# A change to a kernel

A Trainium2 kernel in Tile for eight cores. Each change is traced through the code before it is run; then its result is given, and at the end why.

## The inputs

From the reference program:

~~~python
D_MODEL = 1024
BATCH = 1
SEQ = 1024
DEPTH = 1
CHUNK = 64
HEAD_DIM = 64
A_HEADS = 8
A_KV_HEADS = 2
A_GROUP = A_HEADS // A_KV_HEADS
A_WINDOW = 128
A_WINDOW_CHUNKS = A_WINDOW // CHUNK
B_HEADS = 4
Q_BLOCK = 128
C_WIDTH = 512
CONV_WIDTH = 3
D_FF = -(-8 * D_MODEL // (3 * 256)) * 256
A_WIDTH = A_HEADS * HEAD_DIM
B_WIDTH = B_HEADS * 2 * HEAD_DIM
N_BRANCH = 3
SPLIT_SIZES = (A_HEADS * HEAD_DIM, A_KV_HEADS * HEAD_DIM, A_KV_HEADS * HEAD_DIM,
               B_HEADS * 2 * HEAD_DIM, B_HEADS * 2 * HEAD_DIM, B_HEADS * 2 * HEAD_DIM,
               C_WIDTH, C_WIDTH, C_WIDTH)
SPLIT_POINTS = tuple(int(v) for v in np.cumsum(SPLIT_SIZES)[:-1])
IN_WIDTH = sum(SPLIT_SIZES)
ALPHA = (2 * DEPTH) ** 0.25
BETA = (8 * DEPTH) ** -0.25
NEG = -1e30
EPS = 1e-5
kernel_name = 'hybrid_chunk_causal_encoder'
_drawn_inputs = setup_float32
def setup_float32(seed: int = 0) -> dict:
    key = jax.random.key(0)
    ks = jax.random.split(key, 20)
    f32 = jnp.float32
    nrm = lambda k, shape, scale: jax.random.normal(k, shape, f32) * scale
    return {
        'x': nrm(ks[0], (BATCH, SEQ, D_MODEL), 1.0),
        'w_in': nrm(ks[1], (DEPTH, D_MODEL, IN_WIDTH), D_MODEL ** -0.5),
        'sink': nrm(ks[2], (DEPTH, A_HEADS), 0.5),
        'lam_q1': nrm(ks[3], (DEPTH, HEAD_DIM), 0.1),
        'lam_k1': nrm(ks[4], (DEPTH, HEAD_DIM), 0.1),
        'lam_q2': nrm(ks[5], (DEPTH, HEAD_DIM), 0.1),
        'lam_k2': nrm(ks[6], (DEPTH, HEAD_DIM), 0.1),
        'subln_g': 1.0 + nrm(ks[7], (DEPTH, 2 * HEAD_DIM), 0.02),
        'conv_w': nrm(ks[8], (DEPTH, CONV_WIDTH, C_WIDTH), CONV_WIDTH ** -0.5),
        'w_branch': nrm(ks[9], (DEPTH, N_BRANCH, A_WIDTH, D_MODEL), BETA * A_WIDTH ** -0.5),
        'w_gate': nrm(ks[10], (DEPTH, D_MODEL, N_BRANCH * D_MODEL), D_MODEL ** -0.5),
        'b_gate': nrm(ks[11], (DEPTH, N_BRANCH * D_MODEL), 0.01),
        'w_out': nrm(ks[12], (DEPTH, D_MODEL, D_MODEL), BETA * D_MODEL ** -0.5),
        'ln1_g': 1.0 + nrm(ks[13], (DEPTH, D_MODEL), 0.02),
        'ln1_b': nrm(ks[14], (DEPTH, D_MODEL), 0.01),
        'w_ffn_in': nrm(ks[15], (DEPTH, D_MODEL, 2 * D_FF), D_MODEL ** -0.5),
        'w_ffn_down': nrm(ks[16], (DEPTH, D_FF, D_MODEL), BETA * D_FF ** -0.5),
        'ln2_g': 1.0 + nrm(ks[17], (DEPTH, D_MODEL), 0.02),
        'ln2_b': nrm(ks[18], (DEPTH, D_MODEL), 0.01),
    }
def setup_float32(seed=0):
    import zlib
    import numpy as np
    out = dict(_drawn_inputs(seed))
    spreads = {}
    factors = {'sink': 200.0,
     'lam_q1': 8.0,
     'lam_k1': 8.0,
     'lam_q2': 200.0,
     'lam_k2': 5.06,
     'subln_g': 28.799,
     'b_gate': 8.0,
     'ln1_b': 5.487,
     'ln2_g': 23.878,
     'ln2_b': 48.138}
    for name, (base, spread) in spreads.items():
        noise = np.random.default_rng([zlib.crc32(name.encode()), seed]).standard_normal(out[name].shape)
        drawn = base * np.exp(spread * noise) if base else spread * noise
        out[name] = __import__('jax').numpy.asarray(drawn.astype(out[name].dtype))
    for name, factor in factors.items():
        out[name] = (out[name] * factor).astype(out[name].dtype)
    return out
def setup_inputs():
    return {k: jnp.asarray(v).astype(jnp.bfloat16) for k, v in setup_float32(0).items()}
~~~

## The kernel

This version passes the check below. Lines that stand in the diff are not repeated here, as marked.

~~~python
import numpy as np
import ml_dtypes
from contextlib import ExitStack
import concourse.tile as tile
import concourse.bass as bass
from concourse import mybir
bf = mybir.dt.bfloat16
f32 = mybir.dt.float32
ACT = mybir.ActivationFunctionType
ALU = mybir.AluOpType
AX = mybir.AxisListType
G8 = [list(range(8))]
S = 1024
D = 1024
DFF = 2816
ALPHA = 2.0 ** 0.25
NEG = -1e30
EPS = 1e-5
LAMBDA_INIT = 0.2
NG = 11
def input_shard_spec():
    ax = ("core_a", "core_b", "hbm")
    return {
        "w_gate": (None, None, ax),
        "b_gate": (None, ax),
    }
def _consts():
    t = np.arange(S)
    hi = ((t >> 3) << 3).astype(np.float32)
    lo = (t & 7).astype(np.float32)
    aq = np.zeros((8, 64, S), np.float32)
    ak = np.zeros((8, 64, S), np.float32)
    mB = np.zeros((8, 2, 128, 128), np.float32)
    mA = np.zeros((8, 128, 384), np.float32)
    i = np.arange(128)
    for c in range(8):
        sb = 2.0 ** (-2.0 * (c // 2 + 1))
        aq[c, 0] = -sb * hi
        aq[c, 1] = -sb * lo
        aq[c, 2] = 1
        aq[c, 3] = 1
        ak[c, 0] = 1
        ak[c, 1] = 1
        ak[c, 2] = sb * hi
        ak[c, 3] = sb * lo
        ak[c, 32] = 1
        q = i[:, None]
        k = i[None, :]
        m = np.where(k > q, -2 * sb * (k - q), 0.0)
        m = np.where(k // 64 > q // 64, NEG, m)
        mB[c, 0] = m
        mB[c, 1] = m.T
        sa = 2.0 ** (-(c + 1.0))
        j = np.arange(192)[None, :]
        m = -sa * np.abs(q + 64 - j)
        kc = j // 64
        qc = q // 64
        m = np.where((kc == qc) | (kc == qc + 1), m, NEG)
        mA[c, :, 0:192] = m
        kk = i[:, None]
        qq = np.arange(192)[None, :]
        m = -sa * np.abs(qq - kk)
        dc = qq // 64 - kk // 64
        m = np.where((dc == 0) | (dc == 1), m, NEG)
        mA[c, :, 192:384] = m
    b = lambda a: a.astype(ml_dtypes.bfloat16)
    return b(aq), b(ak), b(mB), b(mA), b(np.eye(128))
def kernel(tc, ins, outs):
    nc = tc.nc
    caq, cak, cmB, cmA, cid = _consts()
    d_aq = nc.inline_tensor(caq, "c_aq")
    d_ak = nc.inline_tensor(cak, "c_ak")
    d_mB = nc.inline_tensor(cmB, "c_mb")
    d_mA = nc.inline_tensor(cmA, "c_ma")
    d_id = nc.inline_tensor(cid, "c_id")
    x = ins["x"][0]
    w_in = ins["w_in"][0]
    sp = nc.sync
    pid = sp.partition_id()
    h_id = pid // 2
    kv_id = pid // 4
    out = outs[0][0]
    es = ExitStack()
    pp = es.enter_context(tc.sbuf_pool(name="pp", bufs=1))
    ps = es.enter_context(tc.psum_pool(name="ps", bufs=1))
    _n = [0]
    def big():
        _n[0] += 1
        return ps.tile([128, 1024], f32, tag="big", bufs=2, name=f"big{_n[0]}")
    def b1(shape=(128, 512), dt=f32):
        _n[0] += 1
        return ps.tile(list(shape), dt, tag="b1", bufs=4, name=f"b1_{_n[0]}")
    ident = pp.tile([128, 128], bf, name="ident")
    wr = es.enter_context(tc.sbuf_pool(name="wr", bufs=1))
    wbr = wr.tile([128, 12, 1024], bf, name="wbr", offset=0)
    wo = wr.tile([128, 8, 1024], bf, name="wo", offset=24576)
    x_own = pp.tile([128, 1024], bf, name="x_own")
    sg_r = pp.tile([128, 8, 3, 128], bf, name="sg_r")
    yab_r = pp.tile([128, 8, 192], bf, name="yab_r")
    yc_r = pp.tile([64, 8, 128], bf, name="yc_r")
    NE = 6
    wf = [pp.tile([128, 8, 512], bf, name=f"wf{g}") for g in range(NE)]
    lamv = pp.tile([128, 4, 64], bf, name="lamv")
    lg = pp.tile([128, 8, 4], bf, name="lg")
    sub_g = pp.tile([128, 1], bf, name="sub_g")
    ph1 = ExitStack()
    p1 = ph1.enter_context(tc.sbuf_pool(name="p1", bufs=1))
    sp.dma_start(out=ident[:], in_=d_id[:, :])
# ... lines 109 to 157 stand in the diff
        for i in range(2):
            sp.dma_start(out=dst[:, :, i * 256:(i + 1) * 256],
# ... lines 160 to 169 stand in the diff
    nc.gpsimd.tensor_copy(lgf[:, :, 0:2], lg[:, :, 0:2])
    subf = pp.tile([128, 1], f32, name="subf")
# ... lines 172 to 234 stand in the diff
            t = g * 4 + u
            lo = 64 if t == 0 else 0
            nc.tensor.matmul(sAv[:, u, lo:192], ident[:], mA[:, lo:192], start=True, stop=False)
            nc.tensor.matmul(sAv[:, u, lo:192], qA[0:96, t * 128:(t + 1) * 128],
                             kA[0:96, t * 128 - 64 + lo:t * 128 + 128], start=False, stop=True)
        if g == 0:
            nc.vector.tensor_reduce(rmA[:, 0:1], sAv[:, 0:1, 64:192], AX.X, ALU.max)
# ... lines 242 to 261 stand in the diff
            t = g * 4 + u
            n = 128 if t == 7 else 192
            nc.tensor.matmul(sAv[:, u, 0:n], ident[:], mA[:, 192:192 + n], start=True, stop=False)
            nc.tensor.matmul(sAv[:, u, 0:n], kA[0:97, t * 128:(t + 1) * 128],
                             qA[0:97, t * 128:t * 128 + n], start=False, stop=True)
        if g == 0:
            nc.scalar.activation(PA[:, 0:4, 0:192], sAv[:, :, 0:192], ACT.Exp)
# ... lines 269 to 276 stand in the diff
            nc.tensor.matmul(o[:, u, 0:65], PA[:, t, 0:128], vA[:, t, 0:65], start=True, stop=(t == 0))
            if t > 0:
                nc.tensor.matmul(o[:, u, 0:65], PA[:, t - 1, 128:256], vA[:, t - 1, 0:65], start=False, stop=True)
        nc.vector.tensor_tensor(lA[:, g * 4:g * 4 + 4], o[:, :, 64], esk[:, g * 4:g * 4 + 4], ALU.add)
        nc.vector.reciprocal(lA[:, g * 4:g * 4 + 4], lA[:, g * 4:g * 4 + 4])
        nc.vector.tensor_tensor(yab[:, g * 4:g * 4 + 4, 0:64], o[:, :, 0:64],
# ... lines 283 to 289 stand in the diff
            c1 = min(n, c0 + 512)
            last = c1 == n
            nc.tensor.matmul(sB[:, c0:c1], qB[0:96, t * 128:(t + 1) * 128], kB[0:96, c0:c1], start=True, stop=not last)
# ... lines 293 to 354 stand in the diff
    sq = p2.tile([128, 4, 128], f32, name="sq")
    nc.scalar.activation(sq[:], ob[:], ACT.Square)
    ss = p2.tile([128, 4], f32, name="ss")
    nc.vector.tensor_reduce(ss[:], sq[:], AX.X, ALU.add)
    nc.vector.tensor_scalar(ss[:], ss[:], 1.0 / 128, EPS, ALU.mult, ALU.add)
    nc.gpsimd.tensor_tensor(ss[:], ss[:], mhalf[:], ALU.pow)
    yb = p2.tile([128, 4, 128], bf, name="yb")
    nc.vector.tensor_tensor(yb[:], ob[:], ss[:].unsqueeze(2).broadcast_to([128, 4, 128]), ALU.mult)
    yaT = p2.tile([128, 4, 128], bf, name="yaT")
# ... lines 364 to 442 stand in the diff
        for m in range(4):
            for k in range(8):
                nc.tensor.matmul(pg[:, m, :], wf[g][:, k, m * 128:(m + 1) * 128], x1T[:, k, :], start=(k == 0), stop=(k == 7))
        tt = p2.tile([128, 2, 128], f32, tag="tt", bufs=2, name=f"tt{g}")
        nc.scalar.activation(tt[:], pg[:, 0:2, :], ACT.Tanh, scale=0.5)
# ... lines 448 to 469 stand in the diff
        c2.wait_inc(c2.sems[0], inc, acquire=[yfin[:]])
    sp.dma_start(out=out.rearrange("(r p) d -> p r d", p=128), in_=yfin[:])
    es.close()
~~~

## The check

Each version is built for the chip and then run in the instruction-level simulator with its race detector on. The run must end, and the outputs must be finite and agree with the reference within bounds. A version can fail by a data race, a semaphore race, a deadlock, NaN or inf, wrong values, a read of memory that it has not written, or a refusal by the build. The simulator fills memory that was never written with NaN and refuses most reads of bytes that still belong to an earlier tile. Tile gives a tile its slot at its first write; tiles of one tag take their slots in the order in which the code first writes them, while other ready work may be reordered; a deadlock over slots is found when the kernel is built. The race detector takes semaphore waits and drains, with what follows from them, as order. Queue order serves between TensorE's matmuls and transposes, except in the row-tile case below; on another engine it does not order a compute instruction's write after an earlier compute instruction's read, whatever the distance. It also counts as data races, when nothing orders them, two engines on one PSUM bank and 32-partition quadrant, reads included; two matmuls from different row tiles of one tiling mode into one bank and quadrant; and two Pool instructions in which different Q7 cores both read or both write the same 16 partitions, the cores being counted from each operand's start partition. A wait on an engine's compute instruction covers its earlier compute instructions. Most reads of SBUF or PSUM bytes last written under another tensor's name are refused, padding included.

## Change 1, to the kernel above

~~~diff
--- before.py
+++ after.py
@@ -109,49 +109,54 @@
     xT = p1.tile([128, 8, S], bf, name="xT")
     w1 = p1.tile([128, 8, 128], bf, name="w1")
     w2 = p1.tile([128, 8, 128], bf, name="w2")
-    wv = p1.tile([128, 8, 192], bf, name="wv")
-    wc = p1.tile([128, 8, 192], bf, name="wc")
+    wv = p1.tile([128, 8, 128], bf, name="wv")
+    wcu = p1.tile([128, 8, 128], bf, name="wcu")
+    wcc = p1.tile([128, 8, 128], bf, name="wcc")
     wg = p1.tile([128, 8, 384], bf, name="wg")
-    xr = []
-    for t in range(8):
-        xt = p1.tile([128, 1024], bf, tag="xr", bufs=4, name=f"xr{t}")
-        sp.dma_start(out=xt[:], in_=x[t * 128:(t + 1) * 128, :])
-        xr.append(xt)
-    def wcol(dst, off, n):
-        sp.dma_start(out=dst, in_=w_in[:, bass.ds(off, n)].rearrange("(k p) c -> p k c", p=128))
-    wcol(w1[:, :, 0:64], pid * 64 + 768, 64)
-    wcol(w1[:, :, 64:128], pid * 64, 64)
-    wcol(w2[:, :, 0:64], pid * 64 + 1280, 64)
-    wcol(w2[:, :, 64:128], kv_id * 64 + 512, 64)
-    wcol(wv[:, :, 0:128], h_id * 128 + 1792, 128)
-    wcol(wv[:, :, 128:192], kv_id * 64 + 640, 64)
     qB = p1.tile([128, S], bf, name="qB")
     kB = p1.tile([128, S], bf, name="kB")
     qA = p1.tile([128, S], bf, name="qA")
     kA = p1.tile([128, S], bf, name="kA")
     mB = p1.tile([128, 2, 128], bf, name="mB")
     mA = p1.tile([128, 384], bf, name="mA")
+    xr = [p1.tile([128, 1024], bf, tag="xr", bufs=8, name=f"xr{t}") for t in range(8)]
+    def lx(t):
+        sp.dma_start(out=xr[t][:], in_=x[t * 128:(t + 1) * 128, :])
+    def wcol(dst, off, n):
+        sp.dma_start(out=dst, in_=w_in[:, bass.ds(off, n)].rearrange("(k p) c -> p k c", p=128))
+    for t in range(4):
+        lx(t)
+    wcol(w1[:, :, 0:64], pid * 64 + 768, 64)
+    wcol(w1[:, :, 64:128], pid * 64, 64)
+    lx(4)
+    lx(5)
+    wcol(w2[:, :, 0:64], pid * 64 + 1280, 64)
+    wcol(w2[:, :, 64:128], kv_id * 64 + 512, 64)
+    lx(6)
+    lx(7)
     sp.dma_start(out=qB[64:128, :], in_=d_aq[bass.ds(pid, 1), :, :].rearrange("o p s -> (o p) s"))
     sp.dma_start(out=kB[64:128, :], in_=d_ak[bass.ds(pid, 1), :, :].rearrange("o p s -> (o p) s"))
     sp.dma_start(out=mB[:], in_=d_mB[bass.ds(pid, 1), :, :, :].rearrange("o m p s -> p (o m) s"))
     sp.dma_start(out=mA[:], in_=d_mA[bass.ds(pid, 1), :, :].rearrange("o p s -> (o p) s"))
-    wcol(wc[:, :, 0:64], pid * 64 + 2816, 64)
-    wcol(wc[:, :, 64:128], pid * 64 + 2304, 64)
-    wcol(wc[:, :, 128:192], pid * 64 + 3328, 64)
-    sp.dma_start(out=wg[:], in_=ins["w_gate"][0].rearrange("(k p) c -> p k c", p=128))
     sink = p1.tile([128, 1], bf, name="sink")
     sp.dma_start(out=sink[:], in_=ins["sink"][0:1, bass.ds(pid, 1)].broadcast_to([128, 1]))
+    wcol(wcu[:, :, 0:64], pid * 64 + 3328, 64)
+    wcol(wcu[:, :, 64:128], kv_id * 64 + 640, 64)
+    wcol(wcc[:, :, 0:64], pid * 64 + 2816, 64)
+    wcol(wcc[:, :, 64:128], pid * 64 + 2304, 64)
+    wcol(wv[:], h_id * 128 + 1792, 128)
+    cw = p1.tile([64, 3], bf, name="cw")
+    sp.dma_start(out=cw[:], in_=ins["conv_w"][0, :, bass.ds(pid * 64, 64)].rearrange("i c -> c i"))
     bg = p1.tile([128, 3], bf, name="bg")
     sp.dma_start(out=bg[:], in_=ins["b_gate"][0].rearrange("(m p) -> p m", p=128))
-    cw = p1.tile([64, 3], bf, name="cw")
-    sp.dma_start(out=cw[:], in_=ins["conv_w"][0, :, bass.ds(pid * 64, 64)].rearrange("i c -> c i"))
+    sp.dma_start(out=wg[:], in_=ins["w_gate"][0].rearrange("(k p) c -> p k c", p=128))
     sp.dma_start(out=x_own[:], in_=x[bass.ds(pid * 128, 128), :])
     for i, nm in enumerate(("lam_q1", "lam_k1", "lam_q2", "lam_k2")):
         sp.dma_start(out=lamv[:, i, :], in_=ins[nm][0:1, :].broadcast_to([128, 64]))
     sp.dma_start(out=sub_g[:], in_=ins["subln_g"][0].rearrange("(p o) -> p o", o=1))
     for i, nm in enumerate(("ln1_g", "ln1_b")):
         sp.dma_start(out=lg[:, :, i], in_=ins[nm][0].rearrange("(k p) -> p k", p=128))
-    for b in range(3):
+    for b in (0, 2, 1):
         sp.dma_start(out=wbr[:, b * 4:(b + 1) * 4, :], in_=ins["w_branch"][0, b].rearrange("(k p) d -> p k d", p=128))
     sp.dma_start(out=wo[:], in_=ins["w_out"][0].rearrange("(k p) d -> p k d", p=128))
     def load_wf(dst, g):
@@ -160,10 +165,15 @@
                          in_=ins["w_ffn_in"][0, :, i * DFF + g * 256:i * DFF + (g + 1) * 256].rearrange("(k p) c -> p k c", p=128))
     for g in range(NE):
         load_wf(wf[g], g)
+    wu = p1.tile([128, 512], bf, name="wu")
+    nc.vector.memset(wu[:], 0.0)
+    nc.vector.memset(qA[64:128, :], 0.0)
+    nc.vector.memset(kA[64:128, :], 0.0)
+    nc.vector.memset(kA[96:97, :], 1.0)
+    sinkf = p1.tile([128, 1], f32, name="sinkf")
+    nc.gpsimd.tensor_copy(sinkf[:], sink[:])
     bgh = p1.tile([128, 3], f32, name="bgh")
     nc.gpsimd.tensor_scalar(bgh[:], bg[:], 0.5, None, ALU.mult)
-    sinkf = p1.tile([128, 1], f32, name="sinkf")
-    nc.gpsimd.tensor_copy(sinkf[:], sink[:])
     cwf = p1.tile([64, 3], f32, name="cwf")
     nc.gpsimd.tensor_copy(cwf[:], cw[:])
     lgf = pp.tile([128, 8, 4], f32, name="lgf")
@@ -172,63 +182,99 @@
     nc.gpsimd.tensor_scalar(subf[:], sub_g[:], 1.0 - LAMBDA_INIT, None, ALU.mult)
     mhalf = pp.tile([128, 4], f32, name="mhalf")
     nc.gpsimd.memset(mhalf[:], -0.5)
-    lpr = pp.tile([128, 2, 64], f32, name="lpr")
-    nc.gpsimd.tensor_tensor(lpr[:, 0, :], lamv[:, 0, :], lamv[:, 1, :], ALU.mult)
-    nc.gpsimd.tensor_tensor(lpr[:, 1, :], lamv[:, 2, :], lamv[:, 3, :], ALU.mult)
-    lsum = pp.tile([128, 2], f32, name="lsum")
-    nc.vector.tensor_reduce(lsum[:], lpr[:], AX.X, ALU.add)
-    lex = pp.tile([128, 2], f32, name="lex")
-    nc.scalar.activation(lex[:], lsum[:], ACT.Exp)
-    nlam = pp.tile([128, 1], f32, name="nlam")
-    nc.vector.tensor_tensor(nlam[:], lex[:, 1:2], lex[:, 0:1], ALU.subtract)
-    nc.vector.tensor_scalar(nlam[:], nlam[:], -LAMBDA_INIT, None, ALU.add)
-    nc.vector.memset(qA[64:128, :], 0.0)
-    nc.vector.memset(kA[64:128, :], 0.0)
-    nc.vector.memset(kA[96:97, :], 1.0)
     vB = p1.tile([128, 8, 132], bf, name="vB")
     vA = p1.tile([128, 8, 68], bf, name="vA")
     nc.gpsimd.memset(vB[:, :, 128:129], 1.0)
     nc.gpsimd.memset(vA[:, :, 64:65], 1.0)
+    PA = p1.tile([128, 8, 256], bf, name="PA")
+    nc.gpsimd.memset(PA[:, :, 192:256], 0.0)
+    z = p1.tile([64, 2 + S], bf, name="z")
+    nc.gpsimd.memset(z[:, 0:2], 0.0)
     ccs = ExitStack()
     cc = ccs.enter_context(tc.collective(
         replica_groups=G8, shared_outs=[sg_r[:], yab_r[:], yc_r[:]], sems=3))
-    def copy(i, o, a, scale=None):
-        if i % 2 == 0:
-            if scale is None:
-                nc.vector.tensor_copy(o, a)
-            else:
-                nc.vector.tensor_scalar(o, a, scale, None, ALU.mult)
+    pe_order = es.enter_context(tc.manual_schedule(engines={mybir.EngineType.PE}))
+    def warm(n):
+        p = b1()
+        for _ in range(n):
+            nc.tensor.matmul(p[:], wu[:, 0:128], wu[:], start=True, stop=True)
+    def vcopy(o, a, scale=None):
+        if scale is None:
+            nc.vector.tensor_copy(o, a)
         else:
-            nc.scalar.activation(o, a, ACT.Copy, scale=1.0 if scale is None else scale)
-    for t in range(8):
+            nc.vector.tensor_scalar(o, a, scale, None, ALU.mult)
+    def acopy(o, a, scale=1.0):
+        nc.scalar.activation(o, a, ACT.Copy, scale=scale)
+    def T(t):
         pt = b1((128, 8, 128), bf)
         for k in range(8):
             nc.tensor.transpose(pt[:, k, :], xr[t][:, k * 128:(k + 1) * 128], ident[:])
-        copy(t, xT[:, :, t * 128:(t + 1) * 128], pt[:])
+        (vcopy if t % 2 == 0 else acopy)(xT[:, :, t * 128:(t + 1) * 128], pt[:])
     def proj(w, c0, c1, half):
         p = b1((c1 - c0, 512))
         for k in range(8):
             nc.tensor.matmul(p[:], w[:, k, c0:c1], xT[:, k, half * 512:(half + 1) * 512], start=(k == 0), stop=(k == 7))
         return p
-    for half in range(2):
-        sl = slice(half * 512, (half + 1) * 512)
-        p = proj(w1, 0, 128, half)
-        copy(0, qB[0:64, sl], p[0:64, :], 0.125)
-        copy(1, qA[0:64, sl], p[64:128, :], 0.125)
-        p = proj(w2, 0, 128, half)
-        copy(0, kB[0:64, sl], p[0:64, :])
-        copy(1, kA[0:64, sl], p[64:128, :])
-    for g in range(4):
-        p = b1((128, 2, 192))
+    hsl = [slice(0, 512), slice(512, 1024)]
+    def P1(h):
+        p = proj(w1, 0, 128, h)
+        vcopy(qB[0:64, hsl[h]], p[0:64, :], 0.125)
+        acopy(qA[0:64, hsl[h]], p[64:128, :], 0.125)
+    def P2(h):
+        p = proj(w2, 0, 128, h)
+        vcopy(kB[0:64, hsl[h]], p[0:64, :])
+        acopy(kA[0:64, hsl[h]], p[64:128, :])
+    def V(g):
+        p = b1((128, 2, 128))
         for u in range(2):
             t = g * 2 + u
             for k in range(8):
                 nc.tensor.matmul(p[:, u, :], xT[:, k, t * 128:(t + 1) * 128], wv[:, k, :], start=(k == 0), stop=(k == 7))
-        copy(0, vB[:, g * 2:g * 2 + 2, 0:128], p[:, :, 0:128])
-        copy(1, vA[:, g * 2:g * 2 + 2, 0:64], p[:, :, 128:192])
+        vcopy(vB[:, g * 2:g * 2 + 2, 0:128], p[:])
+    cu = p1.tile([64, S], bf, name="cu")
+    cb = p1.tile([64, S], bf, name="cb")
+    vaT = p1.tile([64, S], bf, name="vaT")
+    def CU(h):
+        p = proj(wcu, 0, 128, h)
+        acopy(cu[:, hsl[h]], p[0:64, :])
+        acopy(vaT[:, hsl[h]], p[64:128, :])
+    def CC(h):
+        p = proj(wcc, 0, 128, h)
+        nc.vector.tensor_tensor(z[:, 2 + h * 512:2 + (h + 1) * 512], p[0:64, :], cu[:, hsl[h]], ALU.mult)
+        acopy(cb[:, hsl[h]], p[64:128, :])
+    def VA():
+        p = b1((128, 8, 64), bf)
+        for t in range(8):
+            nc.tensor.transpose(p[:, t, :], vaT[:, t * 128:(t + 1) * 128], ident[0:64, 0:64])
+        acopy(vA[:, :, 0:64], p[:])
+    yc = p1.tile([64, S], bf, name="yc")
+    def conv():
+        a0 = p1.tile([64, S], f32, name="a0")
+        a1 = p1.tile([64, S], f32, name="a1")
+        g = nc.gpsimd
+        g.tensor_scalar(a0[:], z[:, 2:2 + S], cwf[:, 2:3], None, ALU.mult)
+        g.tensor_scalar(a1[:], z[:, 1:1 + S], cwf[:, 1:2], None, ALU.mult)
+        g.tensor_tensor(a0[:], a0[:], a1[:], ALU.add)
+        g.tensor_scalar(a1[:], z[:, 0:S], cwf[:, 0:1], None, ALU.mult)
+        g.tensor_tensor(a0[:], a0[:], a1[:], ALU.add)
+        g.tensor_tensor(yc[:], a0[:], cb[:], ALU.mult)
+        inc = cc.remote_dma_broadcast_einops(yc_r[:], yc[:].rearrange("p (t s) -> p t s", s=128), remote_sem=cc.sems[2],
+                                             rearrange="R p S f -> S p R f")
+        cc.wait_inc(cc.sems[2], inc, acquire=[yc_r[:]])
+    sg = p1.tile([128, 8, 3, 128], bf, name="sg")
+    def GT(i):
+        m, h = i // 2, i % 2
+        p = proj(wg, m * 128, (m + 1) * 128, h)
+        tg = p1.tile([128, 512], f32, tag="tg", bufs=2, name=f"tg{m}{h}")
+        nc.scalar.activation(tg[:], p[:], ACT.Tanh, scale=0.5, bias=bgh[:, m:m + 1])
+        nc.gpsimd.tensor_scalar(sg[:, h * 4:h * 4 + 4, m, :], tg[:].rearrange("p (t s) -> p t s", s=128),
+                                0.5, 0.5, ALU.mult, ALU.add)
     yab = p1.tile([128, 8, 192], bf, name="yab")
     rmA = p1.tile([128, 8], f32, name="rmA")
-    for g in range(2):
+    nmA = p1.tile([128, 8], bf, name="nmA")
+    esk = p1.tile([128, 8], f32, name="esk")
+    lA = p1.tile([128, 8], f32, name="lA")
+    def SA(g):
         sA = big()
         sAv = sA[:].rearrange("p (t j) -> p t j", j=256)
         for u in range(4):
@@ -242,20 +288,14 @@
             nc.vector.tensor_reduce(rmA[:, 1:4], sAv[:, 1:4, 0:192], AX.X, ALU.max)
         else:
             nc.vector.tensor_reduce(rmA[:, 4:8], sAv[:, :, 0:192], AX.X, ALU.max)
-    nmA = p1.tile([128, 8], bf, name="nmA")
-    nc.vector.tensor_scalar(nmA[:], rmA[:], sinkf[:], -1.0, ALU.max, ALU.mult)
-    esk = p1.tile([128, 8], f32, name="esk")
-    nc.scalar.activation(esk[:], nmA[:], ACT.Exp, bias=sinkf[:])
+        nc.vector.tensor_scalar(nmA[:, g * 4:g * 4 + 4], rmA[:, g * 4:g * 4 + 4], sinkf[:], -1.0, ALU.max, ALU.mult)
+        nc.scalar.activation(esk[:, g * 4:g * 4 + 4], nmA[:, g * 4:g * 4 + 4], ACT.Exp, bias=sinkf[:])
     def rowform(dst, nm, t0, n):
         p = b1((128, 512))
         for u in range(n):
             nc.tensor.matmul(p[96:97, u * 128:(u + 1) * 128], nm[:, t0 + u:t0 + u + 1], ident[:], start=True, stop=True)
         nc.vector.tensor_copy(dst[96:97, t0 * 128:(t0 + n) * 128], p[96:97, 0:n * 128])
-    rowform(qA, nmA, 0, 4)
-    rowform(qA, nmA, 4, 4)
-    PA = p1.tile([128, 8, 256], bf, name="PA")
-    nc.gpsimd.memset(PA[:, :, 192:256], 0.0)
-    for g in range(2):
+    def STA(g):
         sA = big()
         sAv = sA[:].rearrange("p (t j) -> p t j", j=256)
         for u in range(4):
@@ -269,8 +309,7 @@
         else:
             nc.scalar.activation(PA[:, 4:7, 0:192], sAv[:, 0:3, 0:192], ACT.Exp)
             nc.scalar.activation(PA[:, 7, 0:128], sAv[:, 3, 0:128], ACT.Exp)
-    lA = p1.tile([128, 8], f32, name="lA")
-    for g in range(2):
+    def PVA(g):
         o = b1((128, 4, 68))
         for u in range(4):
             t = g * 4 + u
@@ -283,7 +322,7 @@
                                 lA[:, g * 4:g * 4 + 4].unsqueeze(2).broadcast_to([128, 4, 64]), ALU.mult)
     nmB = p1.tile([128, 8], bf, name="nmB")
     lB = p1.tile([128, 8], f32, name="lB")
-    for t in range(8):
+    def SB(t):
         n = (t + 1) * 128
         sB = big()
         for c0 in range(0, n, 512):
@@ -293,62 +332,115 @@
             if last:
                 nc.tensor.matmul(sB[:, n - 128:n], ident[:], mB[:, 0, :], start=False, stop=True)
         nc.vector.tensor_reduce(nmB[:, t:t + 1], sB[:, 0:n], AX.X, ALU.max, negate=True)
-        rowform(qB, nmB, t, 1)
-    for t in range(8):
+    def R(t0, n):
+        rowform(qB, nmB, t0, n)
+    Pt = {}
+    def STB(t):
         n = (t + 1) * 128
         sT = big()
         for j in range(t + 1):
             sl = slice(j * 128, (j + 1) * 128)
             nc.tensor.matmul(sT[:, sl], kB[0:97, sl], qB[0:97, t * 128:(t + 1) * 128], start=True, stop=(j < t))
         nc.tensor.matmul(sT[:, n - 128:n], ident[:], mB[:, 1, :], start=False, stop=True)
-        P = p1.tile([128, 1024], bf, tag="P", bufs=3, name=f"P{t}")
+        P = p1.tile([128, 1024], bf, tag="P", bufs=2, name=f"P{t}")
         nc.scalar.activation(P[:, 0:n], sT[:, 0:n], ACT.Exp)
+        Pt[t] = P
+    def PVB(t):
+        P = Pt[t]
         o = b1((128, 132))
         for j in range(t + 1):
             nc.tensor.matmul(o[:, 0:129], P[:, j * 128:(j + 1) * 128], vB[:, j, 0:129], start=(j == 0), stop=(j == t))
         nc.vector.reciprocal(lB[:, t:t + 1], o[:, 128:129])
         nc.vector.tensor_scalar(yab[:, t, 64:192], o[:, 0:128], lB[:, t:t + 1], None, ALU.mult)
+    warm(6)
+    for t in range(4):
+        T(t)
+    P1(0)
+    T(4)
+    T(5)
+    P2(0)
+    T(6)
+    T(7)
+    SB(0)
+    SB(1)
+    P1(1)
+    SB(2)
+    SB(3)
+    P2(1)
+    R(0, 2)
+    SA(0)
+    CU(0)
+    R(2, 2)
+    SB(4)
+    SB(5)
+    CU(1)
+    VA()
+    SB(6)
+    SA(1)
+    CC(0)
+    R(4, 2)
+    rowform(qA, nmA, 0, 4)
+    SB(7)
+    CC(1)
+    conv()
+    rowform(qA, nmA, 4, 4)
+    R(6, 2)
+    V(0)
+    STB(0)
+    STA(0)
+    V(1)
+    STB(1)
+    STA(1)
+    V(2)
+    PVB(0)
+    STB(2)
+    V(3)
+    PVA(0)
+    PVB(1)
+    STB(3)
+    PVA(1)
+    PVB(2)
+    STB(4)
+    GT(0)
+    PVB(3)
+    STB(5)
+    GT(1)
+    PVB(4)
+    STB(6)
+    GT(2)
+    PVB(5)
+    STB(7)
+    PVB(6)
+    GT(3)
+    PVB(7)
     inc = cc.remote_dma_broadcast_einops(yab_r[:], yab[:], remote_sem=cc.sems[0], rearrange="R p S f -> S p R f")
     cc.wait_inc(cc.sems[0], inc, acquire=[yab_r[:]])
-    sg = p1.tile([128, 8, 3, 128], bf, name="sg")
-    for m in range(3):
-        for half in range(2):
-            p = proj(wg, m * 128, (m + 1) * 128, half)
-            tg = p1.tile([128, 512], f32, tag="tg", bufs=2, name=f"tg{m}{half}")
-            nc.scalar.activation(tg[:], p[:], ACT.Tanh, scale=0.5, bias=bgh[:, m:m + 1])
-            nc.gpsimd.tensor_scalar(sg[:, half * 4:half * 4 + 4, m, :], tg[:].rearrange("p (t s) -> p t s", s=128),
-                                    0.5, 0.5, ALU.mult, ALU.add)
+    GT(4)
+    GT(5)
+    lpr = pp.tile([128, 2, 64], f32, name="lpr")
+    nc.gpsimd.tensor_tensor(lpr[:, 0, :], lamv[:, 0, :], lamv[:, 1, :], ALU.mult)
+    nc.gpsimd.tensor_tensor(lpr[:, 1, :], lamv[:, 2, :], lamv[:, 3, :], ALU.mult)
+    lsum = pp.tile([128, 2], f32, name="lsum")
+    nc.vector.tensor_reduce(lsum[:], lpr[:], AX.X, ALU.add)
+    lex = pp.tile([128, 2], f32, name="lex")
+    nc.scalar.activation(lex[:], lsum[:], ACT.Exp)
+    nlam = pp.tile([128, 1], f32, name="nlam")
+    nc.vector.tensor_tensor(nlam[:], lex[:, 1:2], lex[:, 0:1], ALU.subtract)
+    nc.vector.tensor_scalar(nlam[:], nlam[:], -LAMBDA_INIT, None, ALU.add)
     inc = cc.remote_dma_broadcast_einops(sg_r[:], sg[:], remote_sem=cc.sems[1], rearrange="R p S m f -> S p R m f")
     cc.wait_inc(cc.sems[1], inc, acquire=[sg_r[:]])
-    z = p1.tile([64, 2 + S], bf, name="z")
-    nc.gpsimd.memset(z[:, 0:2], 0.0)
-    cu = p1.tile([64, S], bf, name="cu")
-    cb = p1.tile([64, S], bf, name="cb")
-    for half in range(2):
-        sl = slice(half * 512, (half + 1) * 512)
-        p = proj(wc, 128, 192, half)
-        copy(1, cu[:, sl], p[:])
-        p = proj(wc, 0, 128, half)
-        nc.vector.tensor_tensor(z[:, 2 + half * 512:2 + (half + 1) * 512], p[0:64, :], cu[:, sl], ALU.mult)
-        copy(1, cb[:, sl], p[64:128, :])
-    a0 = p1.tile([64, S], f32, name="a0")
-    yc = p1.tile([64, S], bf, name="yc")
-    nc.vector.tensor_scalar(a0[:], z[:, 2:2 + S], cwf[:, 2:3], None, ALU.mult)
-    nc.vector.scalar_tensor_tensor(a0[:], z[:, 1:1 + S], cwf[:, 1:2], a0[:], ALU.mult, ALU.add)
-    nc.vector.scalar_tensor_tensor(a0[:], z[:, 0:S], cwf[:, 0:1], a0[:], ALU.mult, ALU.add)
-    nc.vector.tensor_tensor(yc[:], a0[:], cb[:], ALU.mult)
-    inc = cc.remote_dma_broadcast_einops(yc_r[:], yc[:].rearrange("p (t s) -> p t s", s=128), remote_sem=cc.sems[2],
-                                         rearrange="R p S f -> S p R f")
-    cc.wait_inc(cc.sems[2], inc, acquire=[yc_r[:]])
     ccs.close()
     ph1.close()
-    p2 = es.enter_context(tc.sbuf_pool(name="p2", bufs=1))
+    p2 = es.enter_context(tc.sbuf_pool(name="p2", bufs=1, reuse_waits="tile"))
     for g in range(NE, NG):
         w = p2.tile([128, 8, 512], bf, name=f"wf{g}")
         load_wf(w, g)
         wf.append(w)
     wd1 = p2.tile([128, 10, 1024], bf, name="wd1")
     sp.dma_start(out=wd1[:], in_=ins["w_ffn_down"][0, 0:1280, :].rearrange("(k p) d -> p k d", p=128))
+    gb = p2.tile([128, 4, 1024], bf, name="gb")
+    for i, nm in enumerate(("ln1_g", "ln1_b", "ln2_g", "ln2_b")):
+        sp.dma_start(out=gb[:, i, :], in_=ins[nm][0:1, :].broadcast_to([128, 1024]))
     yv = yab_r[:].rearrange("p (h m) f -> p h m f", m=2)
     ob = p2.tile([128, 4, 128], f32, name="ob")
     nc.vector.scalar_tensor_tensor(ob[:], yv[:, :, 1, 64:192], nlam[:], yv[:, :, 0, 64:192], ALU.mult, ALU.add)
@@ -364,79 +456,84 @@
     ybT = p2.tile([128, 4, 128], bf, name="ybT")
     ya2 = p2.tile([128, 4, 128], bf, name="ya2")
     nc.gpsimd.tensor_copy(ya2[:].rearrange("p a (b f) -> p (a b) f", b=2), yab_r[:, :, 0:64])
-    pt = b1((128, 4, 128), bf)
-    for j in range(4):
-        nc.tensor.transpose(pt[:, j, :], ya2[:, j, :], ident[:])
-    nc.scalar.activation(yaT[:], pt[:], ACT.Copy)
-    m0 = p2.tile([128, 8, 128], bf, name="m0")
-    mT = p2.tile([128, 8, 128], bf, name="mT")
-    sgf = sg_r[:].rearrange("p r m f -> p (r m) f")
     yc_x = p2.tile([128, 4, 128], bf, name="yc_x")
     ycv = yc_r[:].rearrange("p (a b) f -> p a b f", b=2)
     nc.gpsimd.tensor_copy(yc_x[0:64], ycv[:, :, 0, :])
     nc.gpsimd.tensor_copy(yc_x[64:128], ycv[:, :, 1, :])
-    def branch_full(b, yT, half):
-        p = b1((128, 4, 128))
+    m0 = p2.tile([128, 8, 128], bf, name="m0")
+    mT = p2.tile([128, 8, 128], bf, name="mT")
+    sgf = sg_r[:].rearrange("p r m f -> p (r m) f")
+    def branch_mm(p, b, yT, half):
         for u in range(4):
             d = half * 4 + u
             for k in range(4):
                 nc.tensor.matmul(p[:, u, :], wbr[:, b * 4 + k, d * 128:(d + 1) * 128], yT[:, k, :], start=(k == 0), stop=(k == 3))
-        return p
+    pC = big()
     for half in range(2):
-        hs = slice(half * 4, half * 4 + 4)
-        p = branch_full(0, yaT, half)
-        nc.vector.tensor_tensor(m0[:, hs, :], p[:], sgf[:, half * 4:half * 4 + 4, :], ALU.mult)
+        branch_mm(pC[:, half * 512:(half + 1) * 512].rearrange("p (u f) -> p u f", f=128), 2, yc_x, half)
+    pt = b1((128, 4, 128), bf)
+    for j in range(4):
+        nc.tensor.transpose(pt[:, j, :], ya2[:, j, :], ident[:])
+    acopy(yaT[:], pt[:])
+    pA = big()
     for half in range(2):
-        hs = slice(half * 4, half * 4 + 4)
-        p = branch_full(2, yc_x, half)
-        mm = p2.tile([128, 4, 128], bf, tag="mm", bufs=2, name=f"mc{half}")
-        nc.vector.tensor_tensor(mm[:], p[:], sgf[:, 16 + half * 4:16 + half * 4 + 4, :], ALU.mult)
-        nc.gpsimd.tensor_tensor(m0[:, hs, :], m0[:, hs, :], mm[:], ALU.add)
+        branch_mm(pA[:, half * 512:(half + 1) * 512].rearrange("p (u f) -> p u f", f=128), 0, yaT, half)
     pt = b1((128, 4, 128), bf)
     for j in range(4):
         nc.tensor.transpose(pt[:, j, :], yb[:, j, :], ident[:])
     nc.vector.tensor_scalar(ybT[:], pt[:], subf[:], None, ALU.mult)
     for half in range(2):
         hs = slice(half * 4, half * 4 + 4)
-        p = branch_full(1, ybT, half)
+        nc.vector.tensor_tensor(m0[:, hs, :], pC[:, half * 512:(half + 1) * 512].rearrange("p (u f) -> p u f", f=128),
+                                sgf[:, 16 + half * 4:16 + half * 4 + 4, :], ALU.mult)
+        mm = p2.tile([128, 4, 128], bf, tag="mm", bufs=2, name=f"mc{half}")
+        nc.vector.tensor_tensor(mm[:], pA[:, half * 512:(half + 1) * 512].rearrange("p (u f) -> p u f", f=128),
+                                sgf[:, half * 4:half * 4 + 4, :], ALU.mult)
+        nc.gpsimd.tensor_tensor(m0[:, hs, :], m0[:, hs, :], mm[:], ALU.add)
+    for half in range(2):
+        hs = slice(half * 4, half * 4 + 4)
+        p = b1((128, 4, 128))
+        branch_mm(p, 1, ybT, half)
         mm = p2.tile([128, 4, 128], bf, tag="mm", bufs=2, name=f"mb{half}")
         nc.vector.tensor_tensor(mm[:], p[:], sgf[:, 8 + half * 4:8 + half * 4 + 4, :], ALU.mult)
         nc.vector.tensor_tensor(mT[:, hs, :], m0[:, hs, :], mm[:], ALU.add)
     st = p2.tile([128, 2, 6], f32, name="st")
     z1 = p2.tile([128, 1024], f32, tag="z", name="z1")
     zp = [b1(), b1()]
-    for k in range(8):
+    for kk in range(2):
         for i in range(2):
-            nc.tensor.matmul(zp[i][:], mT[:, k, :], wo[:, k, i * 512:(i + 1) * 512], start=(k == 0), stop=(k == 7))
+            for k in range(kk * 4, kk * 4 + 4):
+                nc.tensor.matmul(zp[i][:], mT[:, k, :], wo[:, k, hsl[i]], start=(k == 0), stop=(k == 7))
+    warm(13)
     for i in range(2):
-        sl = slice(i * 512, (i + 1) * 512)
-        nc.vector.scalar_tensor_tensor(z1[:, sl], x_own[:, sl], ALPHA, zp[i][:], ALU.mult, ALU.add)
-        nc.vector.bn_stats(st[:, i, :], z1[:, sl])
+        nc.vector.scalar_tensor_tensor(z1[:, hsl[i]], x_own[:, hsl[i]], ALPHA, zp[i][:], ALU.mult, ALU.add)
+        nc.vector.bn_stats(st[:, i, :], z1[:, hsl[i]])
     mv = p2.tile([128, 2], f32, name="mv")
     nc.vector.bn_aggr(mv[:], st[:])
     rs = p2.tile([128, 1], f32, name="rs")
     nc.vector.tensor_scalar(rs[:], mv[:, 1:2], EPS, None, ALU.add)
     nc.gpsimd.tensor_tensor(rs[:], rs[:], mhalf[:, 0:1], ALU.pow)
     zn = p2.tile([128, 1024], bf, name="zn")
-    nc.vector.tensor_scalar(zn[:], z1[:], mv[:, 0:1], rs[:], ALU.subtract, ALU.mult)
     x1T = p2.tile([128, 8, 128], bf, name="x1T")
-    pt = b1((128, 8, 128), bf)
-    for k in range(8):
-        nc.tensor.transpose(pt[:, k, :], zn[:, k * 128:(k + 1) * 128], ident[:])
-        if k % 2 == 0:
-            nc.vector.tensor_scalar(x1T[:, k, :], pt[:, k, :], lgf[:, k, 0:1], lgf[:, k, 1:2], ALU.mult, ALU.add)
-        else:
-            nc.scalar.activation(x1T[:, k, :], pt[:, k, :], ACT.Identity, scale=lgf[:, k, 0:1], bias=lgf[:, k, 1:2])
-    gb = p2.tile([128, 4, 1024], bf, name="gb")
-    for i, nm in enumerate(("ln1_g", "ln1_b", "ln2_g", "ln2_b")):
-        nc.scalar.dma_start(out=gb[:, i, :], in_=ins[nm][0:1, :].broadcast_to([128, 1024]))
+    for i in range(2):
+        nc.vector.tensor_scalar(zn[:, hsl[i]], z1[:, hsl[i]], mv[:, 0:1], rs[:], ALU.subtract, ALU.mult)
+    for i in range(2):
+        pt = b1((128, 4, 128), bf)
+        for u in range(4):
+            k = i * 4 + u
+            nc.tensor.transpose(pt[:, u, :], zn[:, k * 128:(k + 1) * 128], ident[:])
+        for u in range(4):
+            k = i * 4 + u
+            if u % 2 == 0:
+                nc.vector.tensor_scalar(x1T[:, k, :], pt[:, u, :], lgf[:, k, 0:1], lgf[:, k, 1:2], ALU.mult, ALU.add)
+            else:
+                nc.scalar.activation(x1T[:, k, :], pt[:, u, :], ACT.Identity, scale=lgf[:, k, 0:1], bias=lgf[:, k, 1:2])
     r1 = p2.tile([128, 1024], f32, name="r1")
     nc.gpsimd.tensor_tensor(r1[:], zn[:], gb[:, 0, :], ALU.mult)
     nc.gpsimd.tensor_tensor(r1[:], r1[:], gb[:, 1, :], ALU.add)
     nc.gpsimd.tensor_scalar(r1[:], r1[:], ALPHA, None, ALU.mult)
     wd2 = wr.tile([128, 12, 1024], bf, name="wd2", offset=16384)
     sp.dma_start(out=wd2[:], in_=ins["w_ffn_down"][0, 1280:2816, :].rearrange("(k p) d -> p k d", p=128))
-    zd = [big()]
     hT = p2.tile([128, 22, 128], bf, name="hT")
     for g in range(NG):
         pg = b1((128, 4, 128))
@@ -448,22 +545,26 @@
         tu = p2.tile([128, 2, 128], f32, tag="tu", bufs=2, name=f"tu{g}")
         nc.vector.scalar_tensor_tensor(tu[:], tt[:], 1.0, pg[:, 0:2, :], ALU.add, ALU.mult)
         nc.vector.tensor_tensor(hT[:, g * 2:g * 2 + 2, :], tu[:], pg[:, 2:4, :], ALU.mult)
-    for k in range(22):
-        for i in range(2):
-            nc.tensor.matmul(zd[0][:, i * 512:(i + 1) * 512], hT[:, k, :], (wd1[:, k, i * 512:(i + 1) * 512] if k < 10 else wd2[:, k - 10, i * 512:(i + 1) * 512]), start=(k == 0), stop=(k == 21))
     z2 = p2.tile([128, 1024], f32, tag="z", name="z2")
+    st2 = p2.tile([128, 3, 6], f32, name="st2")
+    chunks = [(0, 512), (512, 768), (768, 1024)]
+    for ci, (a, b) in enumerate(chunks):
+        zd = b1()
+        for k in range(22):
+            w = wd1[:, k, a:b] if k < 10 else wd2[:, k - 10, a:b]
+            nc.tensor.matmul(zd[:, 0:b - a], hT[:, k, :], w, start=(k == 0), stop=(k == 21))
+        nc.vector.scalar_tensor_tensor(z2[:, a:b], zd[:, 0:b - a], 0.5, r1[:, a:b], ALU.mult, ALU.add)
+        nc.vector.bn_stats(st2[:, ci, :], z2[:, a:b])
+    mv2 = p2.tile([128, 2], f32, name="mv2")
+    nc.vector.bn_aggr(mv2[:], st2[:])
+    rs2 = p2.tile([128, 1], f32, name="rs2")
+    nc.vector.tensor_scalar(rs2[:], mv2[:, 1:2], EPS, None, ALU.add)
+    nc.gpsimd.tensor_tensor(rs2[:], rs2[:], mhalf[:, 0:1], ALU.pow)
+    of = zn
     for i in range(2):
-        sl = slice(i * 512, (i + 1) * 512)
-        nc.vector.scalar_tensor_tensor(z2[:, sl], zd[0][:, sl], 0.5, r1[:, sl], ALU.mult, ALU.add)
-        nc.vector.bn_stats(st[:, i, :], z2[:, sl])
-    nc.vector.bn_aggr(mv[:], st[:])
-    nc.vector.tensor_scalar(rs[:], mv[:, 1:2], EPS, None, ALU.add)
-    nc.gpsimd.tensor_tensor(rs[:], rs[:], mhalf[:, 0:1], ALU.pow)
-    o1 = z2
-    of = zn
-    nc.vector.tensor_scalar(o1[:], z2[:], mv[:, 0:1], rs[:], ALU.subtract, ALU.mult)
-    nc.vector.tensor_tensor(o1[:], o1[:], gb[:, 2, :], ALU.mult)
-    nc.vector.tensor_tensor(of[:], o1[:], gb[:, 3, :], ALU.add)
+        nc.vector.scalar_tensor_tensor(z2[:, hsl[i]], z2[:, hsl[i]], mv2[:, 0:1], gb[:, 2, hsl[i]], ALU.subtract, ALU.mult)
+    for i in range(2):
+        nc.vector.scalar_tensor_tensor(of[:, hsl[i]], z2[:, hsl[i]], rs2[:], gb[:, 3, hsl[i]], ALU.mult, ALU.add)
     yfin = wr.tile([128, 8, 1024], bf, name="yfin", offset=0)
     with tc.collective(replica_groups=G8, shared_outs=[yfin[:]], sems=1) as c2:
         inc = c2.remote_dma_broadcast_einops(yfin[:], of[:], remote_sem=c2.sems[0], repeat="R p f -> S p R f")
~~~

### Trace

1. The diff, hunk by hunk.
 - Loads: `wv` narrows to 128 columns; `wc` becomes `wcu` and `wcc`; `xr` has 8 slots; the SP load order changes.
 - Constants: new `wu` [128,512] in `p1`, zeroed; `qA`/`kA`/`PA`/`z` memsets move; the `lpr`…`nlam` chain moves later.
 - PE: `manual_schedule` for PE; `warm(n)` multiplies `wu` by itself into a `b1` tile.
 - Projections become functions; `VA` transposes `vaT`; `conv` moves to Pool and sends `yc` early on `sems[2]`.
 - Attention becomes `SA`, `STA`, `PVA`, `SB`, `R`, `STB`, `PVB`; tag `P` drops from 3 slots to 2.
 - Second phase: `p2` takes `reuse_waits="tile"`; `gb` loads on SP; branch 2 and branch 0 outputs sit in two `big` tiles; `warm(13)` follows the `wo` matmuls.
 - Tail: `zn` in halves, three down-projection chunks, `st2`/`mv2`/`rs2`, a fused final norm.

2. SBUF bytes per partition, rounded to 32 per tile. `pp`: 64128. `wr`: 40960. Together 105088. `p1`: 58624 through `xr`, then small loads 192, `wu` 1024, `vB` 2112, `vA` 1088, `PA` 4096, `z` 2080, four 2048 tiles, `a0`+`a1` 8192, `sg` 6144, `tg` 4096, `yab` 3072, statistics 192, `P` 4096: 103200. Sum 208288. For `p2`: weights and `gb` 69632, the rest 37376 plus small tiles 320, giving 107328; sum 212416. The Trainium skill gives about 208 KiB usable, 212992. Both fit, the second by a few hundred bytes.

3. Does the projection order feed the scores? `T(0)`–`T(3)` precede `P1(0)`, which reads columns 0–511. `SB(0)` and `SB(1)` follow `P1(0)` and `P2(0)`. `SB(4)` reads `kB` columns 0–639 after `P2(1)`, and `SB(7)` all 1024. `SA(1)` also follows both second halves. Data dependencies hold on every trip.

4. Are the maximum rows present? `R(0,2)` follows `SB(0)`, `SB(1)`; `R(4,2)` follows `SB(5)`; `R(6,2)` follows `SB(7)` and precedes `STB(0)`. `STA(0)` at t=3 reads `qA` columns 384–575, so it needs both `qA` row calls; both stand before it. `nmA` group 0 has `rmA[:, 0:1]` and `rmA[:, 1:4]`, so no column is unwritten.

5. Could PE order and the slots deadlock? `P` with two slots: `STB(2)` needs P0 freed by `PVB(0)`, which comes earlier. Middle: `STB(5)` needs P3, and `PVB(3)` is earlier. Last: `STB(7)` needs P5, and `PVB(5)` is earlier. `big` tiles are freed by a DVE reduction or an ACT exponential whose inputs are earlier PE work. Banks: 2×2 for `big` and 4 for `b1`, 8 in all. No cycle appears in phase one.

6. Values of V. `V(3)` precedes `PVB(1)`, and `PVB(0)` needs only j=0. `wcu[:, :, 64:128]` is loaded at `kv_id * 64 + 640`, the old `vA` column. `VA` transposes [64,128] to [128,64], with 8×64×2 = 1024 bytes per partition in one bank. All 64-row inputs start at partition 0, so no second row tile arises. `PVA` reads the ones column written by the Pool memset. This closes.

7. `conv`: `z` is p[0:64] (offset 2816) times `cu` (3328), and `cb` is 2304, as before. Taps 2, 1, 0 match `cwf`. All operands are SBUF and start at partition 0, so Pool may run them and the cores stay on their own partitions; Tile places the waits. Each send has its own semaphore and its own `wait_inc`, so no wait can be met by the increments of another send.

8. Second phase arithmetic. `pC` takes branch 2 with gates from 16, `pA` branch 0 with gates from 0, and `m0` sums both. `zp[i]` runs k 0–3, then 4–7, each in its own bank, `start` only at k=0. Chunks 512/256/256 each open a fresh `b1` bank. `bn_stats` gives six values per chunk; the Trainium skill does not say how unequal chunks are weighted. The final pair gives ((z2−mean)·g)·rs+b, the same expression.

9. Who owns `wu` when `warm(13)` runs? The tile is `wu = p1.tile([128, 512], bf, name="wu")`. Then come `ccs.close()`, `ph1.close()`, and `p2 = es.enter_context(tc.sbuf_pool(name="p2", bufs=1, reuse_waits="tile"))`. Far below, `warm(13)` executes `nc.tensor.matmul(p[:], wu[:, 0:128], wu[:], start=True, stop=True)`. `p1` has been closed and its range handed to `p2`; `wu` is not written again.

10. Which bytes? In trace order `wu` begins at 58624+96 = 58720 of the `p1` range and ends at 59744. In `p2`, five `wf` tiles take 0–40960, and `wd1` takes 40960–61440. So `wd1` lies over `wu`. Its load, `sp.dma_start(out=wd1[:], ...)`, stands before `warm(13)` in the code and depends on no second-phase matmul. It can land while the branches run, and the thirteen matmuls then read bytes last written under `wd1`. The results are never used, yet the read itself is what the check refuses.

11. Could the per-tile reuse wait save it? If the release of `wu` counted accesses traced after `ph1.close()`, `wd1` would wait for `warm(13)`; nothing before `warm(13)` needs `wd1` or `gb`, so that case would run through without a cycle. No printed line keeps `wu` alive past the close: contrast `ident`, used late too, which sits in `pp`. The late read of a closed pool therefore stays open.

12. Weighing. The space totals, slot order, semaphores and arithmetic close. The one fault found is the read of `wu` after its pool has ended, over `wd1`'s bytes. The forecast is a refused read of another tile's memory; a builder complaint, a race report on the same bytes, or a harmless wait are the alternatives.

Verdict before the run: it reads memory that it has not written, or goes out of bounds (chance of passing: 27 in 100).

### Result

The version deadlocked.

~~~text
concourse.bass_interp.DeadlockException: Deadlock detected!
Tile wd2_1094 (needed by I-1095, InstDMACopy from kernel.py::536) is waiting for a slot of tag 'offset=16384 bytes=24576 bufs=1 align_bytes=32' of pool 'wr' (bufs=1); live tiles on the bytes of that tag's free slots: wbr_106, wo_107.
Tile yfin_1601 (needed by I-1602, InstRemoteDMABroadcastHostgenTriggerAnt from kernel.py::569) is waiting for a slot of tag 'offset=0 bytes=16384 bufs=1 align_bytes=32' of pool 'wr' (bufs=1); live tiles on the bytes of that tag's free slots: wbr_106.
If tiles on the same bytes must be live at the same time, give one of them other bytes, for example with offset= or a larger ring window.
Core 0, ins I-854, BassTilePoolBoundary (release boundary of pool p1) from kernel.py::433 deadlocked waiting for instruction I-1048, InstMatmult from kernel.py::200 to complete in instruction I-854
Core 0, ins I-854, BassTilePoolBoundary (release boundary of pool p1) from kernel.py::433 deadlocked waiting for instruction I-1050, InstMatmult from kernel.py::200 to complete in instruction I-854
Core 0, ins I-854, BassTilePoolBoundary (release boundary of pool p1) from kernels/tile_o
~~~

## Trying a fix

Steps 9 and 10 name the late read of `wu`; step 11 then wrongly finds no cycle. The boundary I-854, which releases `p1`, waits for I-1048 and I-1050, matmuls at line 200, likely those of `warm(13)`, which reads `wu` from `p1`. They follow the branch and `wo` matmuls in the manual PE order, and those need `p2` tiles, which likely wait for that boundary. `wd2` waits on `wbr` and `wo`, `yfin` on `wbr`: consequences. The message is cut. The change's `warm(13)` set it off. A repair that keeps `warm(13)` in its place can supply a written operand that outlives `p1`. Moving `wu` to `pp` would make step 2's 212416 bytes 213440, above the about 208 KiB usable. `x_own` is in `pp`, 1024 bf16 columns wide. No other `p1` tile is used after the close.

~~~diff
--- before.py
+++ after.py
@@ -195,8 +195,8 @@
         replica_groups=G8, shared_outs=[sg_r[:], yab_r[:], yc_r[:]], sems=3))
     pe_order = es.enter_context(tc.manual_schedule(engines={mybir.EngineType.PE}))
-    def warm(n):
+    def warm(n, w):
         p = b1()
         for _ in range(n):
-            nc.tensor.matmul(p[:], wu[:, 0:128], wu[:], start=True, stop=True)
+            nc.tensor.matmul(p[:], w[:, 0:128], w[:, 0:512], start=True, stop=True)
     def vcopy(o, a, scale=None):
         if scale is None:
@@ -353,5 +353,5 @@
         nc.vector.reciprocal(lB[:, t:t + 1], o[:, 128:129])
         nc.vector.tensor_scalar(yab[:, t, 64:192], o[:, 0:128], lB[:, t:t + 1], None, ALU.mult)
-    warm(6)
+    warm(6, wu)
     for t in range(4):
         T(t)
@@ -505,5 +505,5 @@
             for k in range(kk * 4, kk * 4 + 4):
                 nc.tensor.matmul(zp[i][:], mT[:, k, :], wo[:, k, hsl[i]], start=(k == 0), stop=(k == 7))
-    warm(13)
+    warm(13, x_own)
     for i in range(2):
         nc.vector.scalar_tensor_tensor(z1[:, hsl[i]], x_own[:, hsl[i]], ALPHA, zp[i][:], ALU.mult, ALU.add)
~~~

After the patch the last access to `wu` is in `warm(6)`, so the boundary of `p1` waits only for first-phase work. `x_own` is loaded early, and its only other reader is the residual sum, so no new cycle or byte of space arises. The thirteen results stay unused in one `b1` bank. What remains is a fault that the deadlock hid: the Pool copies into `yc_x` now meet other neighbours. Chance of passing: 77 in 100.

The patched version passed the check.

The run confirms that a live tile in place of `wu` removes the deadlock, and that the Pool copies named in the forecast stop nothing in the check; the patched version was not run on a chip. The patch cures the fault and keeps all thirteen matmuls. It gives up only the use of zeros, and `wd2` waits on no further tile. The printed code shows no second place to mend.

## Why change 1 failed

The release of a pool waits for every access to its tiles that Tile sees, also for one that the code writes after the close; the message's boundary shows this, and `reuse_waits="tile"` does not take that wait away. The branch and `wo` matmuls stand before `warm(13)` in PE's kept order and need `p2` tiles, which wait for that release, so a ring closes. The message is cut before that half of the ring, but the passing patch, which takes away only the late read of `wu`, bears it out. Before the change the second phase read no `p1` tile and had no `warm`, so the release waited only for work written before the close.

On a chip. The build stops while the instructions are being ordered, so no program exists and nothing reaches a chip.

The trace in hindsight. Step 9 found the right lines, but its "its range handed to `p2`" is false, since the range is not free until the release, and steps 10 and 11 drew the wrong consequence. Step 10 took the bytes of `wu` to be free at the close, so that the load of `wd1` could "land while the branches run". Step 11's "No printed line keeps `wu` alive past the close" is false: the late read itself holds the release of `p1`.

Step 11 raised the case of such a wait and dismissed it, since "nothing before `warm(13)` needs `wd1` or `gb`". It asked only which tile lies over `wu`, not what the release of `p1` as a whole holds back. Following PE's code order from `warm(13)` back through `zp`, `mT` and `m0` into `p2` would have shown work behind the close that the release's last reader needs.

Step 5 tested for deadlock only in the first phase, yet step 12 counted slot order as closed and left a deadlock out of its alternatives. Steps 2 to 4 and 6 to 7 cover nothing that the passing run of the patched version contradicts.

To carry over. When an instruction is added after a pool's close, check whether it still reads a tile of that pool; if it does, trace whether that read depends, through data or through the order of its engine, on anything that waits for the release, such as the tiles of the pool opened next.
